# RWKV chunk loop: order of the score products, token-major transposes and first inverse level on the tensor engine, with the matching mask and W0 order on the vector engine

A Trainium2 kernel in raw Bass, reviewed for correctness before it was run.

## The reference

~~~python
import jax, jax.numpy as jnp
from jax import lax
import numpy as np
D_MODEL = 1024
BATCH = 1
SEQ = 128
DEPTH = 1
DEC_BATCH = 1
DEC_SEQ = 1024
PAST_LEN = 128
GRID_W = 64
H_A = 8
N_A = 64
D_A = H_A * N_A
H_B = 8
N_B = 64
D_B = H_B * N_B
LORA_W = 64
LORA_A = 64
LORA_G = 128
D_A_COLS = 3 * D_A + LORA_W + LORA_A + LORA_G
D_IN = D_A_COLS + 3 * D_B
WIN_R = 8
WIN_C = 16
N_EXPERTS = 16
EC_FACTOR = 2
D_EXPERT = 2816
RMS_EPS = 1e-6
GN_EPS = 64e-5
ATTN_SCALE = N_B ** -0.5
NEG_INF = -1e30
kernel_name = 'hybrid_rwkv7_natten_ec_diffusion_step'
def rmsnorm(x, g):
    xf = x.astype(jnp.float32)
    y = xf * lax.rsqrt(jnp.mean(xf * xf, axis=-1, keepdims=True) + RMS_EPS)
    return y.astype(x.dtype) * g
def adaln(cond, w_mod, b_mod):
    mod = jax.nn.silu(cond) @ w_mod + b_mod
    return tuple(m[:, None, :] for m in jnp.split(mod, 6, axis=-1))
def centred_shift(p, mu_prev, mu_next):
    zero = jnp.zeros_like(p[:, :1])
    p_prev = jnp.concatenate([zero, p[:, :-1]], axis=1)
    p_next = jnp.concatenate([p[:, 1:], zero], axis=1)
    return p + mu_prev * (p_prev - p) + mu_next * (p_next - p)
def rwkv_scan(r, decay, k, v, kk, a, s0, reverse):
    xs = tuple(jnp.moveaxis(t.astype(jnp.float32), 1, 0) for t in (r, decay, k, v, kk, a))
    def step(s, inp):
        r_t, w_t, k_t, v_t, kk_t, a_t = inp
        sa = jnp.einsum('bhvk,bhk->bhv', s, -kk_t)
        s = (s * w_t[:, :, None, :] + sa[..., None] * (kk_t * a_t)[:, :, None, :]
             + v_t[..., None] * k_t[:, :, None, :])
        return s, jnp.einsum('bhvk,bhk->bhv', s, r_t)
    s_fin, ys = lax.scan(step, s0.astype(jnp.float32), xs, reverse=reverse)
    return jnp.moveaxis(ys, 0, 1), s_fin
def rwkv_mixer(pa, s0, w0, w_up, a0, a_up, g_up, k_k, k_a, r_k, gn_g, gn_b):
    b, t, _ = pa.shape
    idx = [D_A, 2 * D_A, 3 * D_A, 3 * D_A + LORA_W, 3 * D_A + LORA_W + LORA_A]
    r, k, v, wlo, alo, glo = jnp.split(pa, idx, axis=-1)
    heads = lambda z: z.reshape(b, t, H_A, N_A)
    kkf = heads((k * k_k).astype(jnp.float32))
    kk = kkf * lax.rsqrt(jnp.sum(kkf * kkf, axis=-1, keepdims=True) + 1e-12)
    g = jax.nn.sigmoid(glo) @ g_up
    ys, bonuses, finals = [], [], []
    for d, rev in enumerate((False, True)):
        w_log = -jax.nn.softplus(-(w0[d] + jnp.tanh(wlo) @ w_up[d]).astype(jnp.float32)) - 0.5
        decay = jnp.exp(-jnp.exp(w_log))
        a = jax.nn.sigmoid(a0[d] + alo @ a_up[d])
        kd = k * (1 + (a - 1) * k_a)
        y, s_fin = rwkv_scan(heads(r), heads(decay), heads(kd), heads(v), kk, heads(a), s0[:, d], rev)
        ys.append(y)
        bonuses.append(jnp.sum((heads(r) * heads(kd) * r_k).astype(jnp.float32), axis=-1, keepdims=True))
        finals.append(s_fin)
    yf = ys[0] + ys[1]
    mu = jnp.mean(yf, axis=-1, keepdims=True)
    var = jnp.mean(jnp.square(yf - mu), axis=-1, keepdims=True)
    yn = ((yf - mu) * lax.rsqrt(var + GN_EPS)).reshape(b, t, D_A).astype(pa.dtype)
    y = yn * gn_g + gn_b
    y = y + ((bonuses[0] + bonuses[1]).astype(pa.dtype) * heads(v)).reshape(b, t, D_A)
    return y * g, jnp.stack(finals, axis=1).astype(pa.dtype)
def context_attention(q, k, v):
    b, t, _, _ = q.shape
    s = jnp.einsum('bqhn,bkhn->bhqk', q, k).astype(jnp.float32) * ATTN_SCALE
    p = jax.nn.softmax(s, axis=-1).astype(v.dtype)
    return jnp.einsum('bhqk,bkhn->bqhn', p, v).reshape(b, t, D_B)
def neighbourhood_attention(q, k, v, ctx_k, ctx_v, rpb):
    b, t, h, n = q.shape
    rows = t // GRID_W
    wr = min(WIN_R, rows)
    r_ids = jnp.arange(rows)
    row_start = jnp.clip(r_ids - wr // 2, 0, rows - wr)
    key_rows = row_start[:, None] + jnp.arange(wr)[None, :]
    kg = k.reshape(b, rows, GRID_W, h, n)[:, key_rows].reshape(b, rows, wr * GRID_W, h, n)
    vg = v.reshape(b, rows, GRID_W, h, n)[:, key_rows].reshape(b, rows, wr * GRID_W, h, n)
    qr = q.reshape(b, rows, GRID_W, h, n)
    s_loc = jnp.einsum('brqhn,brkhn->bhrqk', qr, kg).astype(jnp.float32) * ATTN_SCALE
    c_ids = jnp.arange(GRID_W)
    col_start = jnp.clip(c_ids - WIN_C // 2, 0, GRID_W - WIN_C)
    key_col = jnp.arange(wr * GRID_W) % GRID_W
    mask = (key_col[None, :] >= col_start[:, None]) & (key_col[None, :] < col_start[:, None] + WIN_C)
    dr_idx = key_rows - r_ids[:, None] + WIN_R - 1
    dc_idx = jnp.clip(c_ids[None, :] - c_ids[:, None] + WIN_C - 1, 0, 2 * WIN_C - 2)
    bias = rpb[:, dr_idx[:, None, :, None], dc_idx[None, :, None, :]]
    bias = bias.reshape(h, rows, GRID_W, wr * GRID_W).astype(jnp.float32)
    s_loc = jnp.where(mask, s_loc + bias[None], NEG_INF)
    s_ctx = jnp.einsum('brqhn,blhn->bhrql', qr, ctx_k).astype(jnp.float32) * ATTN_SCALE
    p = jax.nn.softmax(jnp.concatenate([s_loc, s_ctx], axis=-1), axis=-1).astype(v.dtype)
    n_loc = wr * GRID_W
    o = (jnp.einsum('bhrqk,brkhn->brqhn', p[..., :n_loc], vg)
         + jnp.einsum('bhrql,blhn->brqhn', p[..., n_loc:], ctx_v))
    return o.reshape(b, t, D_B)
def expert_choice_ffn(h, router, e_gate, e_up, e_down):
    b, t, _ = h.shape
    cap = EC_FACTOR * t // N_EXPERTS
    aff = jax.nn.softmax(jnp.einsum('btd,de->bte', h, router).astype(jnp.float32), axis=-1)
    gate, idx = lax.top_k(jnp.swapaxes(aff, 1, 2), cap)
    bidx = jnp.arange(b)[:, None, None]
    xe = h[bidx, idx]
    hid = jax.nn.silu(jnp.einsum('becd,edf->becf', xe, e_gate)) * jnp.einsum('becd,edf->becf', xe, e_up)
    ye = jnp.einsum('becf,efd->becd', hid, e_down) * gate[..., None].astype(h.dtype)
    return jnp.zeros_like(h).at[bidx, idx].add(ye)
def trunk_layer(x, cond, s0, attend, norm1_g, norm2_g, w_mod, b_mod, w_in, mu_prev, mu_next,
                w0, w_up, a0, a_up, g_up, k_k, k_a, r_k, gn_g, gn_b, w_out,
                router, e_gate, e_up, e_down):
    b, t, _ = x.shape
    sh1, sc1, gt1, sh2, sc2, gt2 = adaln(cond, w_mod, b_mod)
    h = rmsnorm(x, norm1_g) * (1 + sc1) + sh1
    proj = jnp.einsum('btd,de->bte', h, w_in)
    pa = centred_shift(proj[..., :D_A_COLS], mu_prev, mu_next)
    qkv = proj[..., D_A_COLS:].reshape(b, t, 3, H_B, N_B)
    q, k, v = qkv[:, :, 0], qkv[:, :, 1], qkv[:, :, 2]
    ya, s_fin = rwkv_mixer(pa, s0, w0, w_up, a0, a_up, g_up, k_k, k_a, r_k, gn_g, gn_b)
    yb = attend(q, k, v)
    x = x + gt1 * jnp.einsum('bte,ed->btd', jnp.concatenate([ya, yb], axis=-1), w_out)
    h = rmsnorm(x, norm2_g) * (1 + sc2) + sh2
    x = x + gt2 * expert_choice_ffn(h, router, e_gate, e_up, e_down)
    return x, k, v, s_fin
def setup_inputs(seed: int = 0) -> dict:
    key = jax.random.key(seed)
    ks = jax.random.split(key, 40)
    nrm = lambda i, shape, s: jax.random.normal(ks[i], shape, jnp.float32) * s
    return {
        'x_prompt': nrm(0, (BATCH, SEQ, D_MODEL), 1.0),
        'x_sample': nrm(1, (DEC_BATCH, DEC_SEQ, D_MODEL), 1.0),
        'cache_na_k': nrm(2, (DEC_BATCH, DEPTH, PAST_LEN, H_B, N_B), 1.0),
        'cache_na_v': nrm(3, (DEC_BATCH, DEPTH, PAST_LEN, H_B, N_B), 1.0),
        'state_rwkv': nrm(4, (DEC_BATCH, DEPTH, 2, H_A, N_A, N_A), 0.5),
        'c': nrm(5, (DEC_BATCH, D_MODEL), 1.0),
        'c_ctx': nrm(6, (D_MODEL,), 1.0),
        'final_norm_g': 1.0 + nrm(7, (D_MODEL,), 0.05),
        'norm1_g': 1.0 + nrm(8, (DEPTH, D_MODEL), 0.05),
        'norm2_g': 1.0 + nrm(9, (DEPTH, D_MODEL), 0.05),
        'w_mod': nrm(10, (DEPTH, D_MODEL, 6 * D_MODEL), D_MODEL ** -0.5),
        'b_mod': nrm(11, (DEPTH, 6 * D_MODEL), 0.01),
        'w_in': nrm(12, (DEPTH, D_MODEL, D_IN), D_MODEL ** -0.5),
        'mu_prev': jax.random.uniform(ks[13], (DEPTH, D_A_COLS), jnp.float32, 0.0, 0.5),
        'mu_next': jax.random.uniform(ks[14], (DEPTH, D_A_COLS), jnp.float32, 0.0, 0.5),
        'w0': nrm(15, (DEPTH, 2, D_A), 0.5),
        'w_up': nrm(16, (DEPTH, 2, LORA_W, D_A), LORA_W ** -0.5),
        'a0': nrm(17, (DEPTH, 2, D_A), 0.5),
        'a_up': nrm(18, (DEPTH, 2, LORA_A, D_A), LORA_A ** -0.5),
        'g_up': nrm(19, (DEPTH, LORA_G, D_A), LORA_G ** -0.5),
        'k_k': 0.85 + nrm(20, (DEPTH, D_A), 0.05),
        'k_a': 1.0 + nrm(21, (DEPTH, D_A), 0.05),
        'r_k': nrm(22, (DEPTH, H_A, N_A), 0.1),
        'gn_g': 1.0 + nrm(23, (DEPTH, D_A), 0.05),
        'gn_b': nrm(24, (DEPTH, D_A), 0.01),
        'rpb': nrm(25, (DEPTH, H_B, 2 * WIN_R - 1, 2 * WIN_C - 1), 0.1),
        'w_out': nrm(26, (DEPTH, D_MODEL, D_MODEL), D_MODEL ** -0.5),
        'router': nrm(27, (DEPTH, D_MODEL, N_EXPERTS), D_MODEL ** -0.5),
        'e_gate': nrm(28, (DEPTH, N_EXPERTS, D_MODEL, D_EXPERT), D_MODEL ** -0.5),
        'e_up': nrm(29, (DEPTH, N_EXPERTS, D_MODEL, D_EXPERT), D_MODEL ** -0.5),
        'e_down': nrm(30, (DEPTH, N_EXPERTS, D_EXPERT, D_MODEL), D_EXPERT ** -0.5),
    }
def reference(x_prompt, x_sample, cache_na_k, cache_na_v, state_rwkv, c, c_ctx, final_norm_g,
              norm1_g, norm2_g, w_mod, b_mod, w_in, mu_prev, mu_next, w0, w_up, a0, a_up, g_up,
              k_k, k_a, r_k, gn_g, gn_b, rpb, w_out, router, e_gate, e_up, e_down):
    xp = x_prompt
    xs = x_sample
    new_k, new_v, new_s = [], [], []
    for l in range(DEPTH):
        lw = (norm1_g[l], norm2_g[l], w_mod[l], b_mod[l], w_in[l], mu_prev[l], mu_next[l],
              w0[l], w_up[l], a0[l], a_up[l], g_up[l], k_k[l], k_a[l], r_k[l], gn_g[l], gn_b[l],
              w_out[l], router[l], e_gate[l], e_up[l], e_down[l])
        s0_ctx = jnp.zeros((xp.shape[0], 2, H_A, N_A, N_A), jnp.float32)
        xp, k_ctx, v_ctx, s_ctx = trunk_layer(xp, c_ctx[None, :], s0_ctx, context_attention, *lw)
        new_k.append(k_ctx)
        new_v.append(v_ctx)
        new_s.append(s_ctx)
        ck, cv, rl = cache_na_k[:, l], cache_na_v[:, l], rpb[l]
        attend_latent = lambda q, k, v, ck=ck, cv=cv, rl=rl: neighbourhood_attention(q, k, v, ck, cv, rl)
        xs, _, _, _ = trunk_layer(xs, c, state_rwkv[:, l], attend_latent, *lw)
    y_prompt = rmsnorm(xp, final_norm_g)
    y_sample = rmsnorm(xs, final_norm_g)
    return (y_prompt, y_sample, jnp.stack(new_k, axis=1), jnp.stack(new_v, axis=1), jnp.stack(new_s, axis=1))
_drawn_inputs = setup_inputs
def setup_inputs(seed=0):
    import zlib
    import numpy as np
    out = dict(_drawn_inputs(seed))
    spreads = {}
    factors = {'state_rwkv': 6.437, 'b_mod': 2.846, 'gn_g': 2.879, 'gn_b': 23.551, 'rpb': 3.77}
    for name, (base, spread) in spreads.items():
        noise = np.random.default_rng([zlib.crc32(name.encode()), seed]).standard_normal(out[name].shape)
        drawn = base * np.exp(spread * noise) if base else spread * noise
        out[name] = __import__('jax').numpy.asarray(drawn.astype(out[name].dtype))
    for name, factor in factors.items():
        out[name] = (out[name] * factor).astype(out[name].dtype)
    return out
~~~

## The kernel before

This version passed the check below.

Parts that the change does not touch are left out, as marked.

~~~python
from contextlib import ExitStack
import concourse.bass as bass
from concourse import mybir
F32 = mybir.dt.float32
BF16 = mybir.dt.bfloat16
I32 = mybir.dt.int32
U32 = mybir.dt.uint32
ALU = mybir.AluOpType
ACT = mybir.ActivationFunctionType
AX = mybir.AxisListType
P = 128
D = 1024
KD = D // P
NS = 1024
NP = 128
NT = NS + NP
TILES = NT // P
HEADS = 8
HN = 64
DA = HEADS * HN
PAIRS = HEADS // 2
ACOLS = 3 * DA + 256
DIN = ACOLS + 3 * DA
GRID = 64
WR, WC = 8, 16
NE = 16
FE = 2816
FB = FE // P
CAP = 2 * NS // NE
CAPP = 2 * NP // NE
TOK = CAP + CAPP
EPS = 1e-6
GN_EPS = 64e-5
KK_EPS = 1e-12
SCALE = HN ** -0.5
NEG = -1e30
DECAY = 0.6065306597126334
PIECES = [(0, 512), (512, 512), (1024, 128)]
# ... lines 39 to 41 left out
class Chip:
    def __init__(self, nc, ctx):
        self.nc, self.ctx, self.dram, self.sems = nc, ctx, {}, []
        self.passed = nc.alloc_semaphore("passed")
        self.bank = [ctx.enter_context(nc.psum_tensor(f"bank{i}", [P, 512], F32)) for i in range(8)]
    def sb(self, name, shape, dt=F32, ctx=None):
        return (ctx or self.ctx).enter_context(self.nc.sbuf_tensor(name, shape, dt))
    def sem(self, name):
        self.sems.append(self.nc.alloc_semaphore(name))
# ... lines 51 to 77 left out
def modulation(K, A):
    nc = K.nc
    CH = 512
    WB = 4
    NCH = 6 * D // CH
    ctx = ExitStack()
    with ctx:
# ... lines 85 to 109 left out
        with nc.Block() as block:
            @block.sync
            def _(sp):
                for name, row, n, src in (
# ... lines 114 to 117 left out
                        ("norm1_g", V_G1, 8, 0)):
                    sp.dma_start(vrows[row:row + n, :], rows_view(A[name], n, src)).then_inc(rows_in, 16)
                sp.dma_start(brow[:, :], bass.AP(tensor=A["b_mod"].tensor, offset=0, ap=[[0, 2], [1, 6 * D]]))\
                  .then_inc(rows_in, 16)
# ... lines 122 to 201 left out
            def _(pe):
                pe.wait_ge(rows_in, 16 * 15)
                pe.wait_ge(g_chain, 2)
                nc.tensor.transpose(K.bank[0][:, 0:V_ROWS], vrows[:, :], K.ident[0:V_ROWS, 0:V_ROWS]).then_inc(v_t, 1)
                pe.wait_ge(cond_ok, 1)
                for c in range(NCH):
# ... lines 208 to 220 left out
def norm1(K, A):
    nc = K.nc
    ctx = ExitStack()
    with ctx:
# ... lines 225 to 237 left out
        with nc.Block() as block:
            @block.sync
            def _(sp):
                for i in range(TILES):
                    if i >= 3:
                        sp.wait_ge(xn_ok, i - 2)
                    src = A["x_sample"][0, i * P:(i + 1) * P, :] if i < 8 else A["x_prompt"][0, :, :]
                    sp.dma_start(xt[i % 3][:, :], src).then_inc(x_in[i % 3], 16)
            @block.scalar
            def _(act):
# ... lines 248 to 290 left out
            def _(pe):
                for i in range(TILES):
# ... lines 293 to 296 left out
                    for k in range(KD):
                        last = nc.tensor.transpose(K.bank[(0 if k < 4 else 4) + i % 4][:, (k % 4) * P:(k % 4 + 1) * P],
                                                   xn[i % 2][:, k * P:(k + 1) * P], K.ident[:, :])
                        if k % 4 == 3:
                            last.then_inc(t_ok, 1)
def rwkv(K, A):
    nc = K.nc
    ctx = ExitStack()
    PW = NT + 3
    SAMPLE, PROMPT = 1, NS + 2
    LV = 6
    GR = TILES
    ORDER = (1, 0, 2)
    BLK = 3 * PAIRS
    with ctx:
# ... lines 312 to 324 left out
        R, Q, B, KB = ([sb(f"{n}{d}", [P, NT]) for d in range(2)] for n in "RQBK")
# ... lines 326 to 329 left out
        M = [[sb(f"M{d}{h}", [P, 4, P]) for h in range(2)] for d in range(2)]
        T = [sb(f"T{d}", [P, 2, P]) for d in range(2)]
        W = [sb(f"W{d}", [P, 2, P]) for d in range(2)]
        X = [sb(f"X{d}", [P, 2, P]) for d in range(2)]
        XT = [sb(f"XT{d}", [P, P]) for d in range(2)]
        PV = [sb(f"PV{d}", [P, P]) for d in range(2)]
        U = [sb(f"U{d}", [P, P]) for d in range(2)]
        S = [sb(f"S{d}", [P, P]) for d in range(2)]
        ST = [sb(f"ST{d}", [P, P]) for d in range(2)]
# ... lines 339 to 359 left out
        st_out, st_st = sem("state_out"), sem("state_stored")
        tr, tr_ok = sem("tokmajor_psum"), sem("tokmajor_ok")
        mm, mm_ok, w0_ok = sem("M_psum"), sem("M_ok"), sem("W0_ok")
        xt, xt_ok, pps, p_ok = sem("XT_psum"), sem("XT_ok"), sem("PV_psum"), sem("PV_ok")
        ups, u_ok, ops, o_ok = sem("U_psum"), sem("U_ok"), sem("Y_psum"), sem("Y_ok")
        sps, s_ok = sem("S_psum"), sem("S_ok")
        tps, tt_ok = sem("T_psum"), sem("T_copied")
        xps, x_ok, yps, y_ok = sem("X_psum"), sem("X_ok"), sem("TX_psum"), sem("TX_ok")
        VL = 66
        w_in_v = A["w_in"].rearrange("l (k p) n -> p (l k) n", p=P)
        NG = 2 * (GR + 1)
        def chunk_of(d, g):
            return g if g == 8 or d == 0 else 7 - g
        with nc.Block() as block:
# ... lines 374 to 405 left out
            def _(pe):
# ... lines 407 to 414 left out
                def gates(d, rows):
                    for b, col, (at, n) in ((6, 0, PIECES[0]), (7, 0, PIECES[1]), (5, 2 * P, PIECES[2])):
                        last = nc.tensor.matmul(bank[b][:, col:col + n], wup[d][rows, :], lora[rows, at:at + n],
                                                start=True, stop=True)
                    return last
                def full(lhsT, rhs, first):
                    for c, (at, n) in enumerate(PIECES):
                        last = nc.tensor.matmul(bank[first + c][:, 0:n], lhsT, rhs[:, at:at + n],
                                                start=True, stop=True)
                    return last
                for i in range(2):
# ... lines 426 to 430 left out
                pe.wait_ge(lora_ok, 2)
                with pe.Fori(0, PAIRS) as p:
                    pe.wait_ge(up_in, p * 80 + 80)
                    gates(0, slice(0, HN)).then_inc(wg_ps, 1)
                    project(0, 3, pieces=[1])
                    pe.wait_ge(root_ok, p + 1)
                    pe.wait_ge(w_in[1], p * 16 + 32)
                    project(1, 0, pieces=[0])
                    pe.wait_ge(wg_ok, p * 2 + 1)
                    project(0, 3, pieces=[2])
                    pe.wait_ge(rawd, p * 3 + 3)
                    gates(0, slice(HN, P)).then_inc(ag_ps, 1)
                    project(1, 0, pieces=[1, 2])
                    pe.wait_ge(sq_ok, p + 1)
                    pe.wait_ge(ag_ok, p * 2 + 1)
                    full(K.head_ones[:, :], t0, 3).then_inc(norm_ps, 1)
                    pe.wait_ge(norm_ok, p + 1)
                    gates(1, slice(0, HN)).then_inc(wg_ps, 1)
                    pe.wait_ge(rawd, p * 3 + 4)
                    pe.wait_ge(w_in[0], p * 32 + 48)
                    project(0, 0, pieces=[0])
                    pe.wait_ge(wg_ok, p * 2 + 2)
                    gates(1, slice(HN, P)).then_inc(ag_ps, 1)
                    project(0, 0, pieces=[1, 2])
                    pe.wait_ge(ag_ok, p * 2 + 2)
                    full(gup[:, :], sigg, 3).then_inc(gate_ps, 1)
                    pe.wait_ge(st_in, p * 64 + 64)
                    for d in range(2):
                        last = nc.tensor.transpose(bank[6][:, d * P:(d + 1) * P], ST[d][:, :], K.ident[:, :])
                    last.then_inc(st_t, 1)
                    pe.wait_ge(prep_ok, p + 1)
                    pe.wait_ge(rq_ok, p * 2 + 2)
                    pe.wait_ge(rawd, p * 3 + 5)
                    pe.wait_ge(gate_ok, p + 1)
                    pe.wait_ge(s_ok, p * NG + 2)
                    for g in range(GR):
                        def gv(per, i, g=g):
                            return p * (GR * per) + (g * per + i)
                        for d in range(2):
                            at = chunk_of(d, g) * P
                            for q, src in enumerate((Q[d], B[d], KB[d], v)):
                                last = nc.tensor.transpose(bank[6 + d][:, q * P:(q + 1) * P], src[:, at:at + P],
                                                           K.ident[:, :])
                            last.then_inc(tr, 1)
                        if g:
                            pe.wait_ge(o_ok, gv(2, 0))
                        for d in range(2):
                            at = chunk_of(d, g) * P
                            for h in range(2):
                                hs = slice(h * HN, (h + 1) * HN)
                                for q, (a, b) in enumerate(((B, Q), (B, R), (KB, Q), (KB, R))):
                                    last = nc.tensor.matmul(bank[2 * d + h][:, q * P:(q + 1) * P],
                                                            a[d][hs, at:at + P], b[d][hs, at:at + P],
                                                            start=True, stop=True)
                                last.then_inc(mm, 1)
                        pe.wait_ge(s_ok, p * NG + (2 * g + 2))
                        for lev in range(1, LV + 1):
                            for d in range(2):
                                if lev == 1:
                                    pe.wait_ge(w0_ok, gv(2, d + 1))
                                    src = W[d]
                                else:
                                    pe.wait_ge(y_ok, gv(2 * LV, 2 * (lev - 2) + d + 1))
                                    src = T[d]
                                for h in range(2):
                                    last = nc.tensor.transpose(bank[4 + d][:, h * P:(h + 1) * P], src[:, h, :],
                                                               K.ident[:, :])
                                last.then_inc(tps, 1)
                                if lev > 1:
                                    for h in range(2):
                                        last = nc.tensor.matmul(bank[d][:, h * P:(h + 1) * P], M[d][h][:, 0, :],
                                                                T[d][:, h, :], start=True, stop=True)
                                    last.then_inc(xps, 1)
                            if lev == 1:
                                for d in range(2):
                                    pe.wait_ge(tt_ok, gv(2 * LV, d + 1))
                                    for h in range(2):
                                        last = nc.tensor.matmul(bank[d][:, h * P:(h + 1) * P], M[d][h][:, 0, :],
                                                                T[d][:, h, :], start=True, stop=True)
                                    last.then_inc(xps, 1)
                                pe.wait_ge(mm_ok, gv(4, 4))
                            for d in range(2):
                                pe.wait_ge(x_ok, gv(2 * LV, 2 * (lev - 1) + d + 1))
                                pe.wait_ge(tt_ok, gv(2 * LV, 2 * (lev - 1) + d + 1))
                                for h in range(2):
                                    lt, rt = (W[d], X[d]) if lev < LV else (X[d], W[d])
                                    last = nc.tensor.matmul(bank[2 + d][:, h * P:(h + 1) * P], lt[:, h, :],
                                                            rt[:, h, :], start=True, stop=True)
                                last.then_inc(yps, 1)
                        pe.wait_ge(tr_ok, gv(2, 2))
                        for d in range(2):
                            for h in range(2):
                                hs = slice(h * HN, (h + 1) * HN)
                                last = nc.tensor.matmul(bank[7][:, d * P + h * HN:d * P + (h + 1) * HN],
                                                        M[d][h][:, 2, :], tok[d][:, 3, hs], start=True, stop=True)
                            last.then_inc(pps, 1)
                        for d in range(2):
                            pe.wait_ge(y_ok, gv(2 * LV, 2 * (LV - 1) + d + 1))
                            for h in range(2):
                                hs = slice(h * HN, (h + 1) * HN)
                                last = nc.tensor.matmul(bank[6][hs, d * P:(d + 1) * P], tok[d][:, 0, hs],
                                                        W[d][:, h, :], start=True, stop=True)
                            last.then_inc(xt, 1)
                        for d in range(2):
                            pe.wait_ge(s_ok, p * NG + (2 * g + d + 1))
                            pe.wait_ge(xt_ok, gv(2, d + 1))
                            pe.wait_ge(p_ok, gv(2, d + 1))
                            nc.tensor.matmul(bank[d][:, 0:P], XT[d][:, :], S[d][:, :], start=True, stop=False)
                            for h in range(2):
                                hs = slice(h * HN, (h + 1) * HN)
                                last = nc.tensor.matmul(bank[d][:, hs], W[d][:, h, :], PV[d][:, hs],
                                                        start=False, stop=(h == 1))
                            last.then_inc(ups, 1)
                        for d in range(2):
                            at = chunk_of(d, g) * P
                            nc.tensor.matmul(bank[2 + d][:, 0:P], S[d][:, :], R[d][:, at:at + P],
                                             start=True, stop=False)
                            for h in range(2):
                                hs = slice(h * HN, (h + 1) * HN)
                                nc.tensor.matmul(bank[2 + d][hs, 0:P], tok[d][:, 3, hs], M[d][h][:, 3, :],
                                                 start=False, stop=False)
                            pe.wait_ge(u_ok, gv(2, d + 1))
                            for h in range(2):
                                hs = slice(h * HN, (h + 1) * HN)
                                last = nc.tensor.matmul(bank[2 + d][hs, 0:P], U[d][:, hs], M[d][h][:, 1, :],
                                                        start=False, stop=True)
                            last.then_inc(ops, 1)
                            nc.tensor.matmul(bank[4 + d][:, 0:P], tok[d][:, 1, :], U[d][:, :],
                                             start=True, stop=False)
                            nc.tensor.matmul(bank[4 + d][:, 0:P], tok[d][:, 2, :], tok[d][:, 3, :],
                                             start=False, stop=True).then_inc(sps, 1)
                    pe.wait_ge(s_ok, p * NG + NG)
                    for d in range(2):
                        last = nc.tensor.transpose(bank[6][:, d * P:(d + 1) * P], S[d][:, :], K.ident[:, :])
                    last.then_inc(st_t, 1)
                    pe.wait_ge(bonus_in, p + 1)
                    pe.wait_ge(o_ok, p * (2 * GR) + 2 * GR)
                    full(K.head_ones[:, :], aa, 3).then_inc(bonus_ps, 1)
                    pe.wait_ge(y_sum, p + 1)
# ... lines 570 to 577 left out
            def _(act):
                def copy_raw(first):
                    for c, (at, m) in enumerate(PIECES):
                        dst = at + SAMPLE if at < NS else PROMPT
                        last = nc.scalar.activation(raw[:, dst:dst + m], bank[first + c][:, 0:m], ACT.Copy)
                    last.then_inc(rawd, 1)
                def full(out, first, func, **kw):
                    for c, (at, m) in enumerate(PIECES):
                        last = nc.scalar.activation(out[:, at:at + m], bank[first + c][:, 0:m], func, **kw)
                    return last
# ... lines 588 to 603 left out
                with act.Fori(0, PAIRS) as p:
# ... lines 605 to 643 left out
                    for g in range(GR):
                        def gv(per, i, g=g):
                            return p * (GR * per) + (g * per + i)
                        for d in range(2):
                            act.wait_ge(tr, gv(2, d + 1))
                            nc.scalar.activation(flat(tok[d][:, :, :]), bank[6 + d][:, :], ACT.Copy).then_inc(tr_ok, 1)
                        for lev in range(1, LV + 1):
                            for d in range(2):
                                act.wait_ge(tps, gv(2 * LV, 2 * (lev - 1) + d + 1))
                                dst = T[d] if lev == 1 else W[d]
                                nc.scalar.activation(flat(dst[:, :, :]), bank[4 + d][:, 0:2 * P],
                                                     ACT.Copy).then_inc(tt_ok, 1)
                        act.wait_ge(xt, gv(2, 2))
                        for d in range(2):
                            nc.scalar.activation(XT[d][:, :], bank[6][:, d * P:(d + 1) * P],
                                                 ACT.Copy).then_inc(xt_ok, 1)
                        for d in range(2):
                            act.wait_ge(ops, gv(2, d + 1))
                            at = chunk_of(d, g) * P
                            nc.scalar.activation((t0, t1)[d][:, at:at + P], bank[2 + d][:, 0:P],
                                                 ACT.Copy).then_inc(o_ok, 1)
                    act.wait_ge(centred, p + 1)
                    nc.scalar.activation(t1[:, :], t0[:, :], ACT.Square).then_inc(sqd, 1)
# ... lines 667 to 680 left out
            def _(dve):
                link = Link(dve, v_chain)
                V = nc.vector
# ... lines 684 to 688 left out
                def shift(out, c0, mp, mn):
# ... lines 690 to 699 left out
                    last.then_inc(shifted, 1)
                for i, out in enumerate((lora, sigg)):
                    dve.wait_ge(rawd, i + 1)
                    shift(out, lc[:, i:i + 1], K.vecT[:, V_MUPL + i:V_MUPL + i + 1],
# ... lines 704 to 706 left out
                with dve.Fori(0, PAIRS) as p:
# ... lines 708 to 736 left out
                    def products(d):
                        dve.wait_ge(exps_ok, p * 2 + (d + 1))
                        dve.wait_ge(ag_ok, p * 2 + (d + 1))
                        link(V.tensor_tensor(KB[d][:, :], B[d][:, :], k[:, :], ALU.mult))
                        V.tensor_tensor(B[d][:, :], B[d][:, :], aa[:, :], ALU.mult).then_inc(aa_used, 1)
                        dve.wait_ge(aa_used, p * 2 + (d + 1))
                    dve.wait_ge(pair_ok, p + 1)
                    cumulated(0)
                    block(0, k)
                    link(V.tensor_scalar(kk[:, :], k[:, :], pv[:, 10:11], None, ALU.mult))
                    dve.wait_ge(exps_ok, p * 2 + 1)
                    V.tensor_tensor(t0[:, :], kk[:, :], kk[:, :], ALU.mult).then_inc(sq_ok, 1)
                    products(0)
                    dve.wait_ge(aff_ok, p * 2 + 1)
                    link(V.tensor_tensor(KB[0][:, :], KB[0][:, :], kds[:, :], ALU.mult))
                    dve.wait_ge(norm_ok, p + 1)
                    link(V.reciprocal(t1[:, :], t1[:, :]))
                    V.tensor_tensor(kk[:, :], kk[:, :], t1[:, :], ALU.mult).then_inc(kk_ok, 1)
                    dve.wait_ge(kk_ok, p + 1)
                    block(1, r)
                    link(V.tensor_tensor(B[0][:, :], B[0][:, :], kk[:, :], ALU.mult))
                    cumulated(1)
                    block(2, v)
                    products(1)
                    link(V.tensor_tensor(B[1][:, :], B[1][:, :], kk[:, :], ALU.mult))
                    dve.wait_ge(aff_ok, p * 2 + 2)
                    link(V.tensor_tensor(KB[1][:, :], KB[1][:, :], aa[:, :], ALU.mult))
                    V.memset(pc[:, 0:1], 0.0).then_inc(prep_ok, 1)
                    dve.wait_ge(st_t, p * 2 + 1)
                    for d in range(2):
                        c = chunk_of(d, 0)
                        V.tensor_scalar(S[d][:, :], bank[6][:, d * P:(d + 1) * P], e1[:, d, c:c + 1], None,
                                        ALU.mult).then_inc(s_ok, 1)
                    for g in range(GR):
                        def gv(per, i, g=g):
                            return p * (GR * per) + (g * per + i)
                        for d in range(2):
                            for h in range(2):
                                dve.wait_ge(mm, gv(4, 2 * d + h + 1))
                                V.tensor_tensor(M[d][h][:, :, :], bank[2 * d + h][:, :].rearrange("p (q t) -> p q t", t=P),
                                                K.causal[:, d, :, :], ALU.mult).then_inc(mm_ok, 1)
                        for d in range(2):
                            dve.wait_ge(mm_ok, gv(4, 2 * d + 2))
                            for h in range(2):
                                last = V.scalar_tensor_tensor(W[d][:, h, :], M[d][h][:, 0, :], -1.0,
                                                              K.level[:, 1 - d, 0, :], ALU.mult, ALU.mult)
                            link(last)
                            V.tensor_tensor(W[d][:, :, :], W[d][:, :, :],
                                            K.ident[:, :].unsqueeze(1).broadcast_to([P, 2, P]), ALU.add).then_inc(w0_ok, 1)
                        for lev in range(1, LV + 1):
                            for d in range(2):
                                dve.wait_ge(xps, gv(2 * LV, 2 * (lev - 1) + d + 1))
                                V.tensor_tensor(X[d][:, :, :], bank[d][:, 0:2 * P].rearrange("p (h t) -> p h t", t=P),
                                                K.level[:, d, lev, :].unsqueeze(1).broadcast_to([P, 2, P]),
                                                ALU.mult).then_inc(x_ok, 1)
                            for d in range(2):
                                dve.wait_ge(yps, gv(2 * LV, 2 * (lev - 1) + d + 1))
                                dst = T[d] if lev < LV else W[d]
                                V.tensor_tensor(dst[:, :, :], dst[:, :, :],
                                                bank[2 + d][:, 0:2 * P].rearrange("p (h t) -> p h t", t=P),
                                                ALU.subtract).then_inc(y_ok, 1)
                        for d in range(2):
                            dve.wait_ge(pps, gv(2, 2))
                            V.tensor_copy(PV[d][:, :], bank[7][:, d * P:(d + 1) * P]).then_inc(p_ok, 1)
                        for d in range(2):
                            dve.wait_ge(ups, gv(2, d + 1))
                            V.tensor_scalar(U[d][:, :], bank[d][:, 0:P], -1.0, None, ALU.mult).then_inc(u_ok, 1)
                        for d in range(2):
                            c = chunk_of(d, g)
                            dve.wait_ge(sps, gv(2, d + 1))
                            if g == GR - 2:
                                V.memset(S[d][:, :], 0.0).then_inc(s_ok, 1)
                                continue
                            V.tensor_scalar(S[d][:, :], S[d][:, :], e12[:, d, c:c + 1], None, ALU.mult)
                            link(V.scalar_tensor_tensor(ST[d][:, :], bank[4 + d][:, 0:P], e12[:, d, c:c + 1],
                                                        K.head_mask[:, :], ALU.mult, ALU.mult))
                            V.tensor_tensor(S[d][:, :], S[d][:, :], ST[d][:, :], ALU.add).then_inc(s_ok, 1)
                        if g == 0:
                            dve.wait_ge(kds_ok, p + 1)
                            link(V.tensor_tensor(kds[:, :], kds[:, :], k[:, :], ALU.mult))
                        elif g == 1:
# ... lines 818 to 820 left out
                    for d in range(2):
                        V.tensor_copy(ST[d][:, :], bank[6][:, d * P:(d + 1) * P]).then_inc(st_out, 1)
                    dve.wait_ge(o_ok, p * (2 * GR) + 2 * GR)
                    V.tensor_tensor(t0[:, :], t0[:, :], t1[:, :], ALU.add).then_inc(y_sum, 1)
                    dve.wait_ge(bonus_ps, p + 1)
                    for c, (at, n) in enumerate(PIECES):
                        last = V.tensor_tensor(kds[:, at:at + n], v[:, at:at + n], bank[3 + c][:, 0:n], ALU.mult)
                    last.then_inc(bonus_ok, 1)
                    dve.wait_ge(y_sum, p + 1)
                    dve.wait_ge(mean_ps, p + 1)
                    for c, (at, n) in enumerate(PIECES):
                        last = V.scalar_tensor_tensor(t0[:, at:at + n], bank[c][:, 0:n], -1.0 / HN, t0[:, at:at + n],
                                                      ALU.mult, ALU.add)
# ... lines 834 to 843 left out
def attention(K, A):
    nc = K.nc
    ctx = ExitStack()
    ROWS = NS // GRID
    SLOTS = 2 * WR
    TABW = P
    HD = HEADS * (2 * WR - 1)
# ... lines 851 to 857 left out
    NU = len(seq)
    with ctx:
# ... lines 860 to 886 left out
        r_ok, n_ok, pt_ps, pta_ok, ptv_ok = (sem(n) for n in ("recip_ok", "probs_ok", "PT_psum", "PT_act", "PT_dve"))
        o_ps, o_ok = sem("O_psum"), sem("O_ok")
        pair_ok = sem("pair_ok")
        w_in_v = A["w_in"].rearrange("l (k p) n -> p (l k) n", p=P)
        L = HD * TABW
# ... lines 892 to 896 left out
        with nc.Block() as block:
# ... lines 898 to 958 left out
            def _(pe):
                with pe.Fori(0, PAIRS) as p:
                    pe.wait_ge(pair_ok, p + 1)
                    for i in range(3):
# ... lines 963 to 965 left out
                        first = 0 if i != 1 else 3
                        for c, (at, n) in enumerate(PIECES):
                            for kc in range(KD):
                                last = nc.tensor.matmul(bank[first + c][:, 0:n], wblk[i][:, kc, :],
# ... lines 970 to 974 left out
                    for t in range(TILES):
                        last = nc.tensor.transpose(bank[3 + t // 4][:, (t % 4) * P:(t % 4 + 1) * P],
                                                   v[:, t * P:(t + 1) * P], K.ident[:, :])
                    nc.tensor.transpose(bank[5][:, P:2 * P], k[:, NS:NT], K.ident[:, :])
                    nc.tensor.transpose(bank[5][:, 2 * P:3 * P], ckrow[:, :], K.ident[:, :]).then_inc(t_ps, 1)
                    pe.wait_ge(t_ok, p * 3 + 3)
                    def scores(i):
# ... lines 982 to 987 left out
                        if even is None:
                            last = nc.tensor.matmul(a[:, 0:P], qs, k[hs, NS:NT], start=True, stop=True)
                        else:
                            at = even * GRID
                            nc.tensor.matmul(a[:, :], qs, k[hs, at:at + 512], start=True, stop=True)
                            last = nc.tensor.matmul(b[:, 0:P], qs, ck[hs, :], start=True, stop=True)
                            if nrows > WR:
                                last = nc.tensor.matmul(b[:, P:P + GRID], qs, k[hs, at + 512:at + 576],
                                                        start=True, stop=True)
                        last.then_inc(s_ps, 1)
                    def blocks(i):
# ... lines 999 to 1007 left out
                    def turned(i):
# ... lines 1009 to 1012 left out
                        for at, n, _, b in blocks(i):
                            last = nc.tensor.transpose(bank[4 + b // 4][0:n, (b % 4) * P:(b % 4 + 1) * P],
                                                       pr[i % 3][:, at:at + n], K.ident[:, :])
                        last.then_inc(pt_ps, 1)
                    def weighted(i):
# ... lines 1018 to 1021 left out
                        if i >= 2:
                            pe.wait_ge(o_ok, p * NU + (i - 1))
                        todo = blocks(i)
                        for j, (at, n, vals, b) in enumerate(todo):
# ... lines 1026 to 1039 left out
            def _(act):
                with act.Fori(0, PAIRS) as p:
# ... lines 1042 to 1067 left out
                    def heads_out(i):
# ... lines 1069 to 1071 left out
                        nc.scalar.activation(K.yB[hs, bass.ds(p, 1), u * P:(u + 1) * P].rearrange("p a t -> p (a t)"),
                                             bank[6 + h][hs, 0:P], ACT.Copy).then_inc(o_ok, 1)
                    exponentials(0)
                    exponentials(1)
# ... lines 1076 to 1090 left out
            def _(dve):
                V = nc.vector
# ... lines 1093 to 1096 left out
                with dve.Fori(0, PAIRS) as p:
# ... lines 1098 to 1111 left out
                    def biased(i):
# ... lines 1113 to 1127 left out
                        dve.wait_ge(s_ok, p * NU + (i + 1))
                        V.tensor_reduce(st[:, 0, i:i + 1], out[:, 0:n], AX.X, ALU.max, negate=True).then_inc(m_ok, 1)
                    def turned(i):
                        (_, even, nrows, _), _ = seq[i]
# ... lines 1132 to 1147 left out
                    for i in range(NU):
# ... lines 1149 to 1152 left out
                        if i + 1 < NU:
                            turned(i + 1)
                    dve.wait_ge(o_ok, p * NU + NU)
                    V.memset(st[:, 0, 0:1], 0.0).then_inc(pair_ok, 1)
def mod_row(K, part, s):
    return bass.AP(tensor=K.dram["mod_rows"].tensor, offset=(2 * KD * part + s) * P, ap=[[0, P], [2 * P, KD], [1, P]])
def output(K, A):
    nc = K.nc
    ctx = ExitStack()
    with ctx:
# ... lines 1163 to 1184 left out
        with nc.Block() as block:
# ... lines 1186 to 1190 left out
            def _(sp):
# ... lines 1192 to 1201 left out
                for i in range(TILES):
                    if i >= 2:
                        sp.wait_ge(x2_ok, i - 1)
                    src = A["x_sample"][0, i * P:(i + 1) * P, :] if i < 8 else A["x_prompt"][0, :, :]
                    sp.dma_start(xt[i % 2][:, :], src).then_inc(x_in[i % 2], 16)
                    dst = K.dram["ffn"][i * P:(i + 1) * P, :] if i < 8 else K.dram["ffnp"][:, :]
                    sp.dma_start(dst, K.zero[:, :]).then_inc(z_st, 16)
# ... lines 1209 to 1214 left out
            def _(pe):
# ... lines 1216 to 1247 left out
                def affinities(i):
                    pe.wait_ge(aff_ok, i + 1)
                    if i:
                        pe.wait_ge(at_ok, i)
                    nc.tensor.transpose(bank[7][0:NE, 0:P], aff[i % 2][:, :], K.ident[:, :]).then_inc(at_ps, 1)
                for i in range(TILES):
                    product(i, 0)
# ... lines 1255 to 1293 left out
            def _(dve):
                V = nc.vector
# ... lines 1296 to 1308 left out
                def maximum(i):
                    dve.wait_ge(l_ps, i + 1)
                    V.tensor_reduce(st[:, 3, i:i + 1], bank[6][:, 0:NE], AX.X, ALU.max, negate=True).then_inc(max_ok, 1)
                def affinities(i):
                    dve.wait_ge(exp_ok, i + 1)
# ... lines 1314 to 1337 left out
def topk(K, A):
    nc = K.nc
    ctx = ExitStack()
    with ctx:
# ... lines 1342 to 1345 left out
        with nc.Block() as block:
            @block.vector
            def _(dve):
                V = nc.vector
# ... lines 1350 to 1373 left out
def experts(K, A):
    nc = K.nc
    ctx = ExitStack()
    DEPTH = 11
    assert FB % DEPTH == 0
    PER_BANK = 3
    MID = FB // 2
    with ctx:
# ... lines 1382 to 1406 left out
        with nc.Block() as block:
# ... lines 1408 to 1423 left out
            def _(pool):
# ... lines 1425 to 1434 left out
                with pool.Fori(0, NE) as e:
# ... lines 1436 to 1447 left out
                    for src, dst, ix in ((ye, K.dram["ffn"], si), (yp, K.dram["ffnp"], sip)):
                        pool.indirect_dma_start(out=dst[:, :], out_offset=bass.IndirectOffsetOnAxis(ap=ix[:, :], axis=0),
                                                in_=src[:, :], in_offset=None, compute_op=ALU.add).then_inc(sc, 16)
                    K.hold(pool, sc, e * 32 + 32)
                    pool.sem_inc(free, 1)
# ... lines 1453 to 1563 left out
            def _(dve):
                V = nc.vector
# ... lines 1566 to 1606 left out
def final(K, A):
    nc = K.nc
    ctx = ExitStack()
    with ctx:
# ... lines 1611 to 1622 left out
        with nc.Block() as block:
            @block.sync
            def _(sp):
# ... lines 1626 to 1629 left out
                for i in range(TILES):
                    if i >= 4:
                        sp.wait_ge(y_st[i % 4], 16 * (i // 4))
                    src = K.dram["ffn"][i * P:(i + 1) * P, :] if i < 8 else K.dram["ffnp"][:, :]
                    sp.dma_start(f[i % 4][:, :], src).then_inc(f_in[i % 4], 16)
            @block.scalar
            def _(act):
# ... lines 1637 to 1651 left out
            def _(dve):
                V = nc.vector
# ... lines 1654 to 1671 left out
def trunk(nc, A):
    ctx = ExitStack()
    with ctx:
        K = Chip(nc, ctx)
        for name, shape in (("mod_rows", (96, P)), ("spread", (GRID, HEADS * (2 * WR - 1) * P)), ("h2d", (NS, D)),
                            ("h2p", (NP, D)), ("ffn", (NS, D)), ("ffnp", (NP, D))):
            K.dram[name] = nc.dram_tensor("scratch_" + name, shape, F32, kind="Internal").ap()
# ... lines 1679 to 1718 left out
_INS = ["x_prompt", "x_sample", "cache_na_k", "cache_na_v", "state_rwkv", "c", "c_ctx", "final_norm_g", "norm1_g",
        "norm2_g", "w_mod", "b_mod", "w_in", "mu_prev", "mu_next", "w0", "w_up", "a0", "a_up", "g_up", "k_k", "k_a",
        "r_k", "gn_g", "gn_b", "rpb", "w_out", "router", "e_gate", "e_up", "e_down"]
_OUTS = [("y_prompt", (1, NP, D)), ("y_sample", (1, NS, D)), ("new_k", (1, 1, NP, HEADS, HN)),
         ("new_v", (1, 1, NP, HEADS, HN)), ("new_s", (1, 1, 2, HEADS, HN, HN))]
def kernel(**inputs):
# ... lines 1725 to 1729 left out
    for name in _INS:
        a = np.ascontiguousarray(inputs[name])
        arrays["in_" + name] = a
        A[name] = nc.dram_tensor("in_" + name, a.shape, mybir.dt.from_np(a.dtype), kind="ExternalInput").ap()
    for name, shape in _OUTS:
        A[name] = nc.dram_tensor("out_" + name, shape, F32, kind="ExternalOutput").ap()
# ... lines 1736 to 1739 left out
~~~

## The change

The change shortens the serial path at the head of each RWKV chunk. The four score products per head are issued before the token-major transposes. Direction 0 no longer waits for the previous chunk's output copies, because only direction 1's banks are affected by them. The vector engine then masks M and forms W0 one direction at a time, so the tensor engine can start the first inverse level of direction 0 while direction 1 is still being masked.

~~~diff
--- before.py
+++ after.py
@@ -466,24 +466,24 @@
                     for g in range(GR):
                         def gv(per, i, g=g):
                             return p * (GR * per) + (g * per + i)
                         for d in range(2):
-                            at = chunk_of(d, g) * P
-                            for q, src in enumerate((Q[d], B[d], KB[d], v)):
-                                last = nc.tensor.transpose(bank[6 + d][:, q * P:(q + 1) * P], src[:, at:at + P],
-                                                           K.ident[:, :])
-                            last.then_inc(tr, 1)
-                        if g:
-                            pe.wait_ge(o_ok, gv(2, 0))
-                        for d in range(2):
+                            if g and d:
+                                pe.wait_ge(o_ok, gv(2, 0))
                             at = chunk_of(d, g) * P
                             for h in range(2):
                                 hs = slice(h * HN, (h + 1) * HN)
                                 for q, (a, b) in enumerate(((B, Q), (B, R), (KB, Q), (KB, R))):
                                     last = nc.tensor.matmul(bank[2 * d + h][:, q * P:(q + 1) * P],
                                                             a[d][hs, at:at + P], b[d][hs, at:at + P],
                                                             start=True, stop=True)
                                 last.then_inc(mm, 1)
+                        for d in range(2):
+                            at = chunk_of(d, g) * P
+                            for q, src in enumerate((Q[d], B[d], KB[d], v)):
+                                last = nc.tensor.transpose(bank[6 + d][:, q * P:(q + 1) * P], src[:, at:at + P],
+                                                           K.ident[:, :])
+                            last.then_inc(tr, 1)
                         pe.wait_ge(s_ok, p * NG + (2 * g + 2))
                         for lev in range(1, LV + 1):
                             for d in range(2):
                                 if lev == 1:
@@ -495,20 +495,15 @@
                                 for h in range(2):
                                     last = nc.tensor.transpose(bank[4 + d][:, h * P:(h + 1) * P], src[:, h, :],
                                                                K.ident[:, :])
                                 last.then_inc(tps, 1)
-                                if lev > 1:
-                                    for h in range(2):
-                                        last = nc.tensor.matmul(bank[d][:, h * P:(h + 1) * P], M[d][h][:, 0, :],
-                                                                T[d][:, h, :], start=True, stop=True)
-                                    last.then_inc(xps, 1)
+                                if lev == 1:
+                                    pe.wait_ge(tt_ok, gv(2 * LV, d + 1))
+                                for h in range(2):
+                                    last = nc.tensor.matmul(bank[d][:, h * P:(h + 1) * P], M[d][h][:, 0, :],
+                                                            T[d][:, h, :], start=True, stop=True)
+                                last.then_inc(xps, 1)
                             if lev == 1:
-                                for d in range(2):
-                                    pe.wait_ge(tt_ok, gv(2 * LV, d + 1))
-                                    for h in range(2):
-                                        last = nc.tensor.matmul(bank[d][:, h * P:(h + 1) * P], M[d][h][:, 0, :],
-                                                                T[d][:, h, :], start=True, stop=True)
-                                    last.then_inc(xps, 1)
                                 pe.wait_ge(mm_ok, gv(4, 4))
                             for d in range(2):
                                 pe.wait_ge(x_ok, gv(2 * LV, 2 * (lev - 1) + d + 1))
                                 pe.wait_ge(tt_ok, gv(2 * LV, 2 * (lev - 1) + d + 1))
@@ -774,9 +769,8 @@
                             for h in range(2):
                                 dve.wait_ge(mm, gv(4, 2 * d + h + 1))
                                 V.tensor_tensor(M[d][h][:, :, :], bank[2 * d + h][:, :].rearrange("p (q t) -> p q t", t=P),
                                                 K.causal[:, d, :, :], ALU.mult).then_inc(mm_ok, 1)
-                        for d in range(2):
                             dve.wait_ge(mm_ok, gv(4, 2 * d + 2))
                             for h in range(2):
                                 last = V.scalar_tensor_tensor(W[d][:, h, :], M[d][h][:, 0, :], -1.0,
                                                               K.level[:, 1 - d, 0, :], ALU.mult, ALU.mult)
~~~

## The check

The check is the build for the chip, then a run in the instruction-level simulator with its race detector on. The run must end, and the outputs must be finite and agree with the reference within bounds. The ways it can end:

A. it passes
B. a data race: two accesses to the same memory (SBUF, PSUM or DRAM) that nothing orders, a PSUM bank conflict among them
C. a semaphore race: a wait that different increments can meet, or an increment or clear that is not ordered with a wait and can change what the wait sees
D. deadlock or hang: instructions wait on each other for ever, whether the build finds the cycle, the simulator stops, or the run times out
E. NaN or inf turns up in an output or on the way
F. wrong values: finite, but they differ from the reference by more than the check allows
G. a read of memory that was never written or still holds another tile's data, or an access out of bounds
H. the build refuses the kernel: no space, an operand or instruction that the hardware rules do not allow, or a check of the builder such as low-precision accumulation
I. the chip stops the program with an error

## The review, before the run

**Banks 0 and 1, direction 0 products without the `o_ok` wait.** This is the riskiest edit. The guard is now `if g and d: pe.wait_ge(o_ok, gv(2, 0))`, so for d=0 the products go to `bank[2 * d + h]`, banks 0 and 1, with no wait.
- The last readers of those banks in chunk g-1 are the DVE instructions that make `U[d]` from `bank[d][:, 0:P]`, signalled by `u_ok`.
- PE has already run `pe.wait_ge(u_ok, gv(2, d + 1))` for d=0 and d=1 before the last output products of g-1. Both reads are therefore finished.
- `o_ok` covers ACT's reads of `bank[2 + d]`, banks 2 and 3. Only d=1 writes these, and it still waits for p*18 + 2g, which is both copies of every earlier chunk.

**Banks 6 and 7, transposes moved later.** In g-1, bank 6 held XT and bank 7 held PV. PE waited for `xt_ok` and `p_ok` of each direction before that direction's U products. At g=0, bank 6 held the initial state transposes, and `pe.wait_ge(s_ok, p * NG + 2)` before the loop covers their reads. ACT's `tok` copies still wait on `tr`, and PE still waits `tr_ok` at 2 before it reuses these banks.

**M reuse.** DVE overwrites `M[0][h]` after `mm`. The last old readers are PE's output products of g-1. DVE has passed `sps` for both directions of g-1, including at g=7, where the wait precedes the memset. `sps` follows those products in PE's order.

**First level.** PE now transposes W[0], waits `tt_ok` at 12g+1, multiplies into bank 0, then does the same for d=1 into bank 1.
- Bank 1 also held the d=0, h=1 scores, so this overlap needs care. DVE reads banks 0 and 1 into `M[0][0]` and `M[0][1]`, waits `mm_ok` at `gv(4, 2)`, and only then increments `w0_ok` for d=0.
- PE's wait on `w0_ok` at `gv(2, 1)` thus covers both bank reads and the written M[0]. The wait at `gv(2, 2)` covers M[1] in the same way.
- Banks 2 and 3 are next written by the `yps` products, behind the retained `pe.wait_ge(mm_ok, gv(4, 4))`. While PE writes bank 0, DVE may be reading banks 2 and 3, which are different banks.
- Banks 4 and 5 are protected by `pe.wait_ge(s_ok, p * NG + (2 * g + 2))`, which stays in front of the levels.

**DVE merge.** The order is now M00, M01, W[0], M10, M11, W[1]. `dve.wait_ge(mm_ok, gv(4, 2 * d + 2))` matches the two or four increments made so far. W[d]'s last old readers, the U products, precede `sps`. The number of `link` calls is unchanged.

**Counts per chunk.** `tr` 2, `mm` 4, `mm_ok` 4, `w0_ok` 2, `tps`, `xps` and `tt_ok` 12 each: all as before, in the same d order. Each of these semaphores has one incrementing engine in this loop, so no wait can be met by a different producer.

**Deadlock.** PE needs `o_ok` of g-1, which ACT gives at the end of g-1 before it waits for the new `tr`. W[0] needs only `mm` 1 and 2. Masking direction 1 needs `mm` 3 and 4, which PE issues before any level. `tt_ok` for d=0 needs `tr` 1 and 2 and the first `tps`, all issued earlier by PE. DVE waits for `xps` only after W[1]. There is no cycle.

**Numerics and shapes.** The operands, slices and `start=True, stop=True` flags are identical. No accumulation group is open across a moved instruction. The PSUM page of the Trainium skill says that a starting matmul clears the accumulate bits of its whole bank; these products do not accumulate, so the order is harmless. Half-height row tiles for h=0 and h=1 still target different banks.

The least trusted place is the d=0 products issued without `o_ok`, together with any elided consumer that took `mm` to imply finished transposes. In the shown code the consumer of `mm` is DVE, which touches only banks 0 to 3 and M on it.

Chances: A 93%, B 3%, C 1%, D 1%, E 0.3%, F 1%, G 0.2%, H 0.3%, I 0.2%.

Forecast: A

## The result

The version passed the check.

## Which parts matter

Each of these was run through the same check:

- the change without its part at lines 470 to 477 (from `at = chunk_of(d, g) * P`) of the kernel before: failed with a data race ("PsumBankConflict: PSUM bank conflict (core 0): PE WRITE(bank6) and the earlier Activation READ(bank6) both use PSUM bank 6, partitions 0-31, and nothing orders them: the earlier instruction is Activation instruction #103 and engine PE is only synchronized with Activation instructions through #102. Two engines may not access one 2048-byte PSUM bank within the same 32-partition quadrant at the same time, reads included and whether or not their bytes overlap (here partitions 0-127 on Activation and 0-127 on PE): the bank is one single-ported RAM per partiti")
- the change without its part at lines 486 to 486 (from `pe.wait_ge(s_ok, p * NG + (2 * g + 2))`) of the kernel before: deadlocked ("DeadlockException: Deadlock detected! / simulate(): machine quiescent with 15 timeline(s) still parked — deadlock: /   core 0 I-1089: parked on DeviceAcquire { device: Engine { engine: PE, component: WAIT_STAGE }, role: OTHER, parts: DeviceParts { mask: 65535, mode: 0 } }")
- the change without its part at lines 499 to 510 (from `if lev > 1:`) of the kernel before: passed the check

## Why

**What the edit leaves in place.** Every moved block keeps its writes, its increments and its place relative to the waits that guard its banks. Only one wait is narrowed: `pe.wait_ge(o_ok, gv(2, 0))` now runs under `if g and d:` instead of `if g:` before both directions.

**Direction 0 products without `o_ok`.**
- They write `bank[2 * d + h]`, which for d=0 is banks 0 and 1.
- The last readers there in the previous chunk are the DVE instructions that make `U[d]` from `bank[d][:, 0:P]`. PE passed `pe.wait_ge(u_ok, gv(2, d + 1))` for both d inside the output products of that chunk.
- `o_ok` counts ACT's copies from `bank[2 + d]`, banks 2 and 3, and of the score products only those of d=1 write there. At chunk g the wait asks for 18p + 2g, which is exactly both copies of each earlier chunk.
- Dropping the guard altogether, or moving it behind the d=1 products, would let PE write banks 2 or 3 under ACT's read (not run).

**Transposes moved behind the products.**
- Banks 6 and 7 held XT and PV in the previous chunk. PE waited `xt_ok` and `p_ok` of each direction before that direction's U products, so the reads were finished before the next chunk.
- ACT then overwrites `tok` only after `tr`. PE raises `tr` after its own matmuls that read the old `tok`.

**What the partial runs show about the move.**
- Leaving out the first part keeps the old transposes and still adds the new ones, so each chunk transposes twice. The first set raises `tr`, ACT starts its copy from `bank[6 + d]`, and the second set writes bank 6 with no `tr_ok` wait between. The tool reported that pair, PE write against Activation read on bank 6. That hybrid also keeps the old `if g:` wait, so it says nothing against the narrowed wait.
- Leaving out the second part removes the transposes, so nothing raises `tr` in the loop. In code order ACT stands at `act.wait_ge(tr, gv(2, d + 1))`, ahead of its T copies that raise `tt_ok`. PE, after its first W[0] transposes, stands at `pe.wait_ge(tt_ok, gv(2 * LV, d + 1))`. PE therefore waits for ACT, and ACT waits for transposes that no longer exist. The tool confirms a deadlock with PE parked, but does not say at which wait.

**First level merged per direction.**
- PE may now write bank 0 for d=0 while DVE masks d=1 from banks 2 and 3, which are other banks.
- Bank 1 held the h=1 scores of d=0. DVE raises `w0_ok` for d=0 only after `dve.wait_ge(mm_ok, gv(4, 2 * d + 2))`, so both reads of banks 0 and 1 are done.
- `pe.wait_ge(mm_ok, gv(4, 4))` still stands before the products into banks 2 and 3. By the code it adds no ordering there: PE has already waited `w0_ok` for d=1, which DVE raises only after `mm_ok` reaches the same count (not run without it).
- The run without this part also passed. It is thus a reordering that correctness does not need.

**DVE merge.** W[0] is formed after two `mm_ok` increments and W[1] after four, which is what the wait asks for each d.

**What is not settled.** The DVE merge has no run of its own, and neither has the narrowed `o_ok` wait with everything else as before. The passing full run covers both together. The omitted lines of the loop were not read.

## On a chip

The simulator pass does not show that the chunk loop gets faster; nothing shown measures time before or after. The PSUM page of the Trainium skill says the chip does not arbitrate a collision on one bank and quadrant but raises an error, so a run on the chip still rests on the orderings above, which the race detector accepted.

## The review in hindsight

The forecast was right. The deciding step was the treatment of banks 0 and 1: "`o_ok` covers ACT's reads of `bank[2 + d]`, banks 2 and 3. Only d=1 writes these, and it still waits". It paired each bank with its own last reader instead of treating the narrowed wait as a general barrier. The step on the first level, which tied `w0_ok` for d=0 to both mask reads, was equally sound.

One real gap is small. The review checked the banks behind the moved transposes and noted that ACT's `tok` copies still wait on `tr`, but it did not name the readers of the old `tok`. PE's program order closes it, since the matmuls reading the old `tok` are issued before the transposes.

The named least trusted place mixes the concrete `o_ok` question with a vague "any elided consumer"; the first half alone would have been enough.

## What to carry to other kernels

When a wait is narrowed to one branch, list which banks that branch writes and which reads the semaphore counts; the other branch needs its own ordering, here `u_ok`. When a producer block is moved, make sure it appears exactly once: doubled, it wrote a PSUM bank with nothing ordering the write after the bank's reader, and missing, the run deadlocked. A failure with part of a change left out may come from the half-applied state, so rebuild that hybrid before drawing a conclusion from it.
